# A change to a kernel

A Trainium2 kernel in raw Bass. Each change is traced through the code before it is run; then its result is given, and at the end why.

## The inputs

From the reference program:

~~~python
D_MODEL = 1024
BATCH = 1
SEQ = 256
DEPTH = 4
N_MIXERS = 3
HEAD_DIM = 64
N_HEADS = 12
MIX_WIDTH = N_HEADS * HEAD_DIM
N_MEM = 256
N_MEM_HEADS = 4
MEM_WIDTH = N_MEM_HEADS * HEAD_DIM
ROPE_DIM = HEAD_DIM // 4
ROPE_THETA = 500000.0
POS_OFFSET_RANGE = 8192
IDX_HEADS = 8
IDX_DIM = 64
TOPK_MAX = 256
QBLOCK_A = 64
DIL_PAIRS = ((128, 1), (512, 4), (2048, 16))
B_GROUP_HEADS = 4
B_V_DIM = MIX_WIDTH // B_GROUP_HEADS
MOBA_BLOCK = 256
MOBA_TOPK = 3
QBLOCK_C = 16
D_FF = -(-8 * D_MODEL // (3 * 256)) * 256
ALPHA = (2 * DEPTH) ** 0.25
BETA = (8 * DEPTH) ** -0.25
LN_EPS = 1e-5
WIDTH_A = 3 * MIX_WIDTH + IDX_HEADS * IDX_DIM + IDX_HEADS + IDX_DIM + MEM_WIDTH
WIDTH_BC = 3 * MIX_WIDTH + MEM_WIDTH
DEPTH_2 = 2
RW_HEADS = 8
RW_HEAD = 64
RW_DIM = RW_HEADS * RW_HEAD
RW_LORA_W = 64
RW_LORA_A = 64
RW_LORA_G = 128
RW_SPLITS = [RW_DIM, 2 * RW_DIM, 3 * RW_DIM, 3 * RW_DIM + RW_LORA_W,
             3 * RW_DIM + RW_LORA_W + RW_LORA_A]
SG_GROUPS = 4
SG_CHUNK = 128
def setup_inputs(seed=0):
    out = dict(first_inputs(seed))
    for name, value in second_inputs(seed + 1).items():
        if name != "x":
            out[name + "_2"] = value
    return out
def setup_inputs(seed=0):
    import zlib
    import numpy as np
    out = dict(_drawn_inputs(seed))
    spreads = {}
    factors = {'mem_ln_g': 8.0,
     'mem_ln_b': 5.239,
     'idx_kn_g': 6.04,
     'idx_kn_b': 8.0,
     'rw_w2_2': 8.0,
     'rw_a0_2': 2.786,
     'rw_k_k_2': 6.945,
     'rw_k_a_2': 4.851,
     'rw_gn_g_2': 8.0,
     'rw_gn_b_2': 8.0,
     'sg_ln_g_2': 8.0,
     'sg_ln_b_2': 8.0,
     'mla_q_norm_2': 8.0,
     'mla_kv_norm_2': 8.0,
     'moe_b_group_2': 8.0,
     'moe_b_expert_2': 8.0}
    for name, (base, spread) in spreads.items():
        noise = np.random.default_rng([zlib.crc32(name.encode()), seed]).standard_normal(out[name].shape)
        drawn = base * np.exp(spread * noise) if base else spread * noise
        out[name] = jnp.asarray(drawn.astype(out[name].dtype))
    for name, factor in factors.items():
        out[name] = (out[name] * factor).astype(out[name].dtype)
    return out
~~~

## The kernel

This version passes the check below. Parts that the changes do not touch are left out, as marked.

~~~python
import math
from contextlib import ExitStack, contextmanager
import numpy as np
import concourse.bass as bass
from concourse import mybir
ALU = mybir.AluOpType
ACT = mybir.ActivationFunctionType
AX = mybir.AxisListType
F32 = mybir.dt.float32
I32 = mybir.dt.int32
U32 = mybir.dt.uint32
P = 128
D = 1024
SEQ = 256
NT = SEQ // P
KD = D // P
# ... lines 17 to 27 left out
WIDTH_A = 3 * MIX + IDX_HEADS * DH + IDX_HEADS + DH + MEM_HEADS * DH
WIDTH_BC = 3 * MIX + MEM_HEADS * DH
# ... lines 30 to 44 left out
XA_HEADS = 4
# ... lines 46 to 61 left out
FIRST_CHUNKS = (((2304, 512), (2816, 328), (0, 512), (512, 512), (1024, 512), (1536, 512), (2048, 256)), BC_CHUNKS, BC_CHUNKS)
# ... lines 63 to 78 left out
    lo = ROUTER_CONST + CONST_AT[name][0] - CONST_AT["numbers"][0]
# ... lines 80 to 111 left out
class Tally:
    def __init__(self, sem, ahead=0):
        self.sem = sem
        self.n = -ahead
        self.turn = None
    def skip(self, k=1):
        self.n += k
    def next(self, k=1):
        self.n += k
        return self.value()
    def due(self):
        self.n += 1
        return self.turn is not None or self.n > 0
    def value(self):
        if self.turn is None:
            return self.n
        i, per = self.turn
        assert self.n > 0
        return i * per + self.n
@contextmanager
def rounds(eng, count, per):
    first = {t: t.n for t in per}
    with eng.Fori(0, count) as i:
# ... lines 135 to 137 left out
        for t, k in per.items():
            assert t.n - first[t] == k, (t.sem, t.n - first[t], k)
# ... lines 140 to 143 left out
def build(nc, A, out):
    ctx = ExitStack()
    with ctx:
        def sem(name):
            return ctx.enter_context(nc.semaphore(name))
        def psum(name, banks):
            return ctx.enter_context(nc.psum_tensor(name, [P, banks, 512], F32))
        ring = ctx.enter_context(nc.sbuf_tensor("ring", [P, RING, SLOT], F32))
        x = ctx.enter_context(nc.sbuf_tensor("x", [P, NT, D], F32))
        ident = ctx.enter_context(nc.sbuf_tensor("ident", [P, P], F32))
        causal = ctx.enter_context(nc.sbuf_tensor("causal", [P, NT, SEQ], F32))
        small = ctx.enter_context(nc.sbuf_tensor("small", [P, 128], F32))
# ... lines 156 to 169 left out
        xT = at(0, KD, SEQ)
        mixT = at(2048, KD, SEQ)
        memT = at(4096, KD, SEQ)
        PROJ = 6144
# ... lines 174 to 180 left out
        ATT = QKT + 21 * SEQ + NT * 512
        S1 = at(ATT, 2, NT, 1, SEQ)
        Pn = at(ATT + 3072, 2, NT, SEQ)
        PT = at(ATT + 4096, 2, NT, SEQ)
# ... lines 185 to 259 left out
        xa_v = at(PROJ, NT, D)
        xa_qT = at(PROJ + 2048, KD, SEQ)
        xa_kT = at(16128, KD, SEQ)
# ... lines 263 to 267 left out
        negmax = small[:, 64:68].rearrange("p (b t) -> p b t", b=2)
        rowsum = small[:, 68:72].rearrange("p (b t) -> p b t", b=2)
# ... lines 270 to 278 left out
        lin = psum("lin", 4)
        trp = psum("trp", 2)
        sco = psum("sco", 2)
        slot_full = [sem(f"slot_full{s}") for s in range(RING)]
        slots_used = sem("slots_used")
        x_loaded, input_loaded = sem("x_loaded"), sem("input_loaded")
        proj_done = sem("proj_done")
        tr_full, tr_done = sem("tr_full"), sem("tr_done")
# ... lines 287 to 293 stand in the diff
        pair_logits, pair_maxima, pair_exps = sem("pair_logits"), sem("pair_maxima"), sem("pair_exps")
        pair_turned, pair_PT_done = sem("pair_turned"), sem("pair_PT_done")
        pair_summed, pair_stored = sem("pair_summed"), sem("pair_stored")
# ... lines 297 to 330 left out
            lo = t * (P if causal_pair else SEQ)
            return slice(lo, lo + (P * (t + 1) if causal_pair else SEQ))
        def turned_columns(k, causal_pair):
# ... lines 334 to 339 stand in the diff
            return slice(lo, lo + 3 * n) if g is None else slice(lo + n * g, lo + n * g + n)
        UNIT_ITEMS = [(u, g) for u in range(2) for g in range(3)]
        UNIT_ORDER = (0, 1, 2, 6, 7, 3, 4, 5)
        block = ctx.enter_context(nc.Block())
        @block.sync
        def _(sp):
            free = Tally(slots_used, ahead=RING)
            place = [0]
            def slot():
                if free.due():
                    sp.wait_ge(slots_used, free.value())
# ... lines 351 to 353 left out
            def load(s, lo, hi, src):
                dst = ring[:, s, lo:hi]
                if len(src.shape) == 3:
                    dst = dst.rearrange("p (k n) -> p k n", k=src.shape[1])
                sp.dma_start(dst, src).then_inc(slot_full[s], 16)
# ... lines 359 to 367 left out
            def load_units_out(w):
                def halves(s, u, c):
                    for e in range(2):
                        src = w[384 * u + 192 * e:384 * u + 192 * e + 192, c:c + 512].rearrange("(j r) n -> r j n", r=64)
                        place_at = UNIT_ORDER.index(3 * u) % 4
                        dst = ring[64 * e:64 * e + 64, s, 512 * place_at:512 * (place_at + 3)].rearrange("p (j n) -> p j n", j=3)
                        sp.dma_start(dst, src).then_inc(slot_full[s], 16)
# ... lines 375 to 398 left out
            def load_moe(layer):
# ... lines 400 to 413 left out
                with rounds(sp, PAIRS, {free: RING}) as i:
                    first, second = [list(pieces(i * 2 + n, "(p k) n -> p k n")) for n in range(2)]
# ... lines 416 to 422 left out
                with sp.If(overflow):
                    sp.wait_ge(slots_used, place[0])
                    with rounds(sp, EXPERTS, {t_added: 1}) as i:
                        sp.wait_ge(rest_added[layer], t_added.next())
                        for n, src in enumerate(pieces(i, "(k p) n -> p k n")):
                            dst = ring[:, n, :].rearrange("p (k n) -> p k n", k=src.shape[1])
                            sp.dma_start(dst, src).then_inc(rest_loaded[layer], 16)
# ... lines 430 to 433 left out
            sp.dma_start(ident[:, :], const("ident")).then_inc(x_loaded, 16)
# ... lines 435 to 529 left out
        def _(pe):
            full = [Tally(s) for s in slot_full]
            place = [0]
            t_proj = Tally(proj_done, ahead=2)
# ... lines 534 to 542 stand in the diff
            t_y = Tally(y_added)
            t_taken = Tally(y_taken)
            t_selected, t_out = Tally(selected), Tally(pair_out)
            t_gm = Tally(gm_done, ahead=2)
# ... lines 547 to 553 stand in the diff
                place[0] += 1
                pe.wait_ge(slot_full[s], full[s].next(16 * loads))
                return s
# ... lines 557 to 559 left out
            def mm(o, lhsT, rhs, start=True, stop=True):
                return nc.tensor.matmul(o, lhsT, rhs, start=start, stop=stop)
            def output_linear(srcT, free_slots=0, between=None, order=tuple(range(KD)), stored=None, placed=tuple(range(KD)), loads=1):
                w = []
                waited = set()
                for t in range(NT):
                    done = 0
                    if t == NT - 1 and between is not None:
                        between()
                    for c in range(2):
                        for i, b in enumerate(order):
                            if t == 0 and i % 4 == 0:
                                w.append(ring[:, slot(loads), :].rearrange("p (k n) -> p k n", k=4))
                            if t == NT - 1 and done == 10:
                                x_columns(0)
                            if stored is not None and b not in waited:
                                pe.wait_ge(*stored[b])
                                waited.add(b)
                            j = placed.index(b)
                            last = mm(lin[:, 2 * t + c, :], srcT[:, b, t * P:(t + 1) * P], w[2 * c + j // 4][:, j % 4, :],
                                      start=i == 0, stop=i == KD - 1)
                            done += 1
                            if free_slots:
                                last.then_inc(slots_used, 1)
                                free_slots -= 1
                            if t == NT - 1 and i % 4 == 3:
                                last.then_inc(slots_used, 1)
                    if t == 0:
                        last.then_inc(pe_for_vec, 1)
            def even_lin():
                lin_items[0] += lin_items[0] % 2
            def linear_by_tile(srcT, K, widths, between, told_apart=False):
# ... lines 592 to 594 left out
                for i, n in enumerate(widths):
                    pair = 2 * (lin_items[0] % 2)
                    lin_items[0] += 1
                    if t_proj.due():
                        pe.wait_ge(proj_done, t_proj.value())
# ... lines 600 to 617 left out
            def linear_chunk(srcT, K, n, after_each=None):
                kt = K // P
                per = min(4, kt)
                pair = 2 * (lin_items[0] % 2)
                lin_items[0] += 1
                if t_proj.due():
                    pe.wait_ge(proj_done, t_proj.value())
# ... lines 625 to 638 left out
            def next_memory_kv(between):
                even_lin()
                pair = 2 * (lin_items[0] % 2)
                lin_items[0] += 1
                if t_proj.due():
                    pe.wait_ge(proj_done, t_proj.value())
                for half in range(2):
                    w = ring[:, slot(), :].rearrange("p (k n) -> p k n", k=4)
                    for t in range(NT):
# ... lines 648 to 650 left out
                        if half == 1 and t == 0:
                            between()
                last.then_inc(slots_used, 1)
            def transposes(pieces, free_slots=0):
                b = tr_items[0] % 2
                tr_items[0] += 1
                if t_tr.due():
                    pe.wait_ge(tr_done, t_tr.value())
                for j, src in enumerate(pieces):
                    ins = nc.tensor.transpose(trp[0:src.free_size(), b, j * P:(j + 1) * P], src, ident[:, :])
# ... lines 661 to 666 left out
            def memory_columns():
                for t in range(NT):
                    pe.wait_ge(ln_done, t_ln.next())
                    for b in range(0, KD, 4):
                        transposes([memrows[:, t, (b + j) * P:(b + j + 1) * P] for j in range(4)], 1 if t == NT - 1 and b == 0 else 0)
            def x_columns(t, free_slots=0):
                pe.wait_ge(ln_done, t_ln.next())
                for b in range(0, KD, 4):
# ... lines 675 to 717 stand in the diff
                def logits(i):
                    j = base + i
                    parts, _, causal_pair = pairs[i]
# ... lines 721 to 723 left out
                    for t in range(NT):
                        c = logit_columns(t, causal_pair)
                        for n in range(len(parts[0])):
                            for e in range(2):
                                qT, kT = parts[e][n]
                                last = mm(logit_bank(j, e)[:, c], qT[:, t * P:(t + 1) * P], kT[:, 0:c.stop - c.start],
                                          start=n == 0, stop=n == len(parts[0]) - 1)
# ... lines 731 to 743 left out
                def values(i):
                    j = base + i
                    _, v, causal_pair = pairs[i]
                    pe.wait_ge(pair_PT_done, 2 * j + 2)
                    if j >= 2:
                        pe.wait_ge(pair_stored, j - 1)
                    if i == 0 and banks_free is not None:
                        banks_free()
                    bank = lin[:, 2 + j % 2, :]
                    for at_column, weights in ((0, v), (SEQ, None)):
                        for k in range(NT):
                            c = turned_columns(k, causal_pair)
                            lo = at_column + SEQ - (c.stop - c.start)
                            for e in range(2):
                                last = mm(bank[64 * e:64 * e + 64, lo:at_column + SEQ], weights[e][k] if weights else ones[:, :],
                                          pair_PT[j % 2][:, e, c], start=k == 0, stop=k == NT - 1)
                    last.then_inc(pair_summed, 1)
# ... lines 761 to 763 left out
                pe.wait_ge(proj_done, t_proj.n + 2)
# ... lines 765 to 812 left out
            def ffn():
                def gate_and_up(u):
                    gate, up = slot(), slot()
                    for f in range(2):
                        if t_gu_free.due():
                            pe.wait_ge(h_done, t_gu_free.value())
# ... lines 819 to 834 left out
                for u in range(FFN_UNITS):
                    gate_and_up(u)
                    if u == 0:
                        pe.wait_ge(proj_done, t_proj.n + 2)
# ... lines 839 to 854 left out
                for u in held:
                    for f in range(2):
                        if u == held[-1] and f == 1:
# ... lines 858 to 864 stand in the diff
                    if t_proj.due():
                        pe.wait_ge(proj_done, t_proj.value())
                    w = []
                    for _ in range(2):
                        w.append(ring[:, slot(), :].rearrange("p (k n) -> p k n", k=4))
                    for blk in range(4):
# ... lines 871 to 876 stand in the diff
                            if blk == 3 and k % 4 == 3:
                                last.then_inc(slots_used, 1)
            def mixer_ab():
                def held_chunk(n, per, t, w):
                    if t_proj.due():
                        pe.wait_ge(proj_done, t_proj.value())
                    lin_items[0] += 1
                    if not w:
                        w += [ring[:, slot(), 0:per * n].rearrange("p (k n) -> p k n", k=per) for _ in range(KD // per)]
                    for k in range(KD):
                        last = mm(lin[:, t, 0:n], xT[:, k, t * P:(t + 1) * P], w[k // per][:, k % per, :], start=k == 0, stop=k == KD - 1)
                    last.then_inc(lin_full, 1)
                even_lin()
                linear_by_tile(xT, D, (512, 512), lambda: x_columns(1, 1), True)
# ... lines 891 to 918 left out
                w, values = [], []
# ... lines 920 to 942 left out
                for t in range(NT):
# ... lines 944 to 950 left out
                    for h in range(RW_HEADS):
                        r = slice(64 * (h % 2), 64 * (h % 2) + 64)
                        if t_gm.due():
                            pe.wait_ge(gm_done, t_gm.value())
# ... lines 955 to 1038 left out
            def mla():
                def pair_of_banks():
                    pair = 2 * (lin_items[0] % 2)
                    lin_items[0] += 1
                    if t_proj.due():
                        pe.wait_ge(proj_done, t_proj.value())
                    return pair
                def columns_of_heads(w, width, first, free_slots=0):
                    for c in range(2):
                        pair = pair_of_banks()
# ... lines 1049 to 1067 left out
                pair = pair_of_banks()
# ... lines 1069 to 1076 left out
                for c in range(2):
                    pair = pair_of_banks()
# ... lines 1079 to 1094 left out
                first = attend_pairs(pairs)
                output_linear(mixT, stored={b: (pair_stored, first + 1 + b) for b in range(KD)})
            def memory_attention(layer):
                if layer == 0:
                    even_lin()
                    linear_columns(memT, 2, lambda: x_columns(1, 2))
                    linear(memT, D, D)
                else:
                    next_memory_kv(lambda: x_columns(1, 2))
# ... lines 1104 to 1116 stand in the diff
                w = ring[:, s, 0:KD * 36].rearrange("p (k n) -> p k n", k=KD)
                for t in range(NT):
                    if t == 1:
# ... lines 1120 to 1122 left out
                    for k in range(KD):
                        mm(o, xT[:, k, t * P:(t + 1) * P], w[:, k, :], start=k == 0, stop=False)
# ... lines 1125 to 1206 left out
                with pe.If(overflow):
                    pe.wait_ge(y_added, t_y.value())
# ... lines 1209 to 1231 left out
            for layer in range(FIRST_LAYERS):
                kind = kind_of(layer)
                proj = projA if kind == 0 else projBC
                width = WIDTH_A if kind == 0 else WIDTH_BC
# ... lines 1236 to 1259 left out
                def index_scores():
                    await_transposes()
                    for t in range(NT):
                        for h in range(0, IDX_HEADS, 4):
                            for step in range(2):
                                for o in range(2):
                                    if step == 0:
                                        if t_dots.due():
                                            pe.wait_ge(dots_done, t_dots.value())
# ... lines 1269 to 1290 left out
                elif kind == 1:
                    linear_chunk(xT, D, widths[3])
                    sequence_heads()
                    pe.wait_ge(proj_done, t_proj.n + 2)
                    memory_heads()
                    score_units()
                else:
                    linear_chunk(xT, D, widths[3])
                    linear_chunk(xT, D, widths[4])
                    pe.wait_ge(proj_done, t_proj.n + 1)
# ... lines 1301 to 1307 left out
                if kind == 1:
                    hold(1)
                    turn_unit(0)
                    pe.wait_ge(proj_done, t_proj.n + 2)
                    pe.wait_ge(unit_masked, len(UNIT_ITEMS))
                    first = attend_pairs(mem_pairs, lambda: unit_values(0, lin[:, 2:4, :], proj), lambda: pe.wait_ge(unit_stored, 1))
                    turn_unit(1)
                    unit_values(1, sco[:, :, :], proj)
                    output_linear(mixT, 1, order=UNIT_ORDER, placed=UNIT_ORDER, loads=3,
                                  stored={b: (unit_stored, b // 3 + 1) if b < 6 else (pair_stored, first + b - 5) for b in range(KD)})
                else:
                    first = attend_pairs(mem_pairs + pairs, last_chunk)
                    output_linear(mixT, 0, order=(0, 1, 2, 3, 6, 7, 4, 5),
                                  stored={b: (pair_stored, first + 1 + (b + 2 if b < 6 else b - 6)) for b in range(KD)})
# ... lines 1322 to 1358 left out
        def _(act):
            used = Tally(slots_used)
            t_tr, t_smax, t_pt, t_pv = Tally(tr_full), Tally(smax_done), Tally(pt_full), Tally(pv_full)
# ... lines 1362 to 1373 left out
            def evacuate_chunks(K, chunks, dst):
                for lo, n in chunks:
                    act.wait_ge(slots_used, used.next(max(1, K // 512)))
                    pair = 2 * (lin_items[0] % 2)
                    lin_items[0] += 1
                    proj_items[0] += 1
                    nc.scalar.activation(dst[:, :, lo:lo + n], lin[:, pair:pair + 2, 0:n],
                                         ACT.Copy).then_inc(proj_done, 1)
            def evacuate_transposes(dst, rows=P, scale=1.0):
# ... lines 1383 to 1387 left out
                nc.scalar.activation(dst, trp[0:rows, b, 0:n].rearrange("p (a b) -> p a b", a=shape[1]),
                                     ACT.Copy, scale=scale).then_inc(tr_done, 1)
# ... lines 1390 to 1395 left out
            def attend_pairs(kinds, between=None):
                base, count = pairs_done[0], len(kinds)
                pairs_done[0] += count
                def exps(i, e):
                    j, causal_pair = base + i, kinds[i]
                    act.wait_ge(pair_maxima, 2 * j + e + 1)
                    if not causal_pair and j >= 3:
                        act.wait_ge(pair_turned, 2 * (j - 3) + 2)
                    for t in range(NT):
                        c = logit_columns(t, causal_pair)
                        p = pair_P[j % 3][:, e, c]
                        last = nc.scalar.activation(p, p if causal_pair else logit_bank(j, e)[:, c], ACT.Exp, bias=pair_max[:, j % 3, e, t:t + 1],
                                                    scale=-1.0 if causal_pair else 1.0)
                    last.then_inc(pair_exps, 1)
                def turned(i, e):
# ... lines 1411 to 1415 left out
                    nc.scalar.activation(pair_PT[j % 2][:, e, 0:n], trp[:, e, 0:n], ACT.Copy).then_inc(pair_PT_done, 1)
                for e in range(2):
                    exps(0, e)
                if between is not None:
                    between()
                for i in range(count):
                    for e in range(2):
                        if i + 1 < count:
                            exps(i + 1, e)
                        turned(i, e)
            def unit_exponents(u):
                act.wait_ge(unit_maxima, u + 1)
                for e in range(2):
                    for t in range(NT):
                        p = unit_P[u][:, e, unit_columns(t)]
                        last = nc.scalar.activation(p, p, ACT.Exp, bias=unit_max[:, u, e, t:t + 1], scale=-1.0)
                last.then_inc(unit_exps, 1)
            def unit_turns(u):
                if u:
                    act.wait_ge(unit_summed, u)
# ... lines 1436 to 1465 stand in the diff
                        if f == 0:
                            act.wait_ge(gu_full, t_gu.next())
                        else:
                            act.wait_ge(slots_used, used.next(2))
                        if t_h.due():
                            act.wait_ge(h_done, t_h.value())
# ... lines 1472 to 1475 left out
            def mixer_ab():
                even_lin()
                for lo, n in (AB_GATE, AB_UNIT):
                    act.wait_ge(lin_full, t_lin.next())
                    pair = 2 * (lin_items[0] % 2)
                    lin_items[0] += 1
                    proj_items[0] += 1
                    nc.scalar.activation(p_ab[:, :, lo:lo + n], lin[:, pair:pair + 2, 0:n], ACT.Gelu_apprx_tanh).then_inc(proj_done, 1)
                evacuate_transposes(wmT)
                def held_chunk(which, t):
# ... lines 1486 to 1489 left out
                    nc.scalar.activation(p_ab[:, t, lo:lo + n], lin[:, t, 0:n], ACT.Copy).then_inc(proj_done, 1)
                def shift(which):
                    lo, n = AB_MIXED[which]
                    dst = shifted[which]
                    act.wait_ge(proj_done, proj_items[0])
                    act.dma_start(dst[16:P, :, :], p_ab[15:P - 1, :, lo:lo + n]).then_inc(shift_loaded[which], 16)
                    act.dma_start(dst[1:16, :, :], p_ab[0:15, :, lo:lo + n]).then_inc(shift_loaded[which], 16)
                    act.dma_start(dst[0:1, 1, :], p_ab[P - 1:P, 0, lo:lo + n]).then_inc(shift_loaded[which], 16)
# ... lines 1498 to 1511 left out
                def exponents(t):
# ... lines 1513 to 1517 left out
                    nc.scalar.activation(rw_pexc, lin[:, 2, :], ACT.Exp).then_inc(exps_done, 1)
                    nc.scalar.activation(rw_decay[:, t, :, :].rearrange("p a b -> p (a b)"), sco[:, t, 0:8], ACT.Exp).then_inc(act_for_vec, 1)
                def shift_values(t):
                    lo, n = AB_VALUES
                    act.wait_ge(proj_done, proj_items[0])
# ... lines 1523 to 1537 left out
                for t in range(NT):
                    for pair in range(4):
                        evacuate_transposes(rwT[:, pair, :, :])
# ... lines 1541 to 1543 left out
                    nc.scalar.activation(rw_Z, lin[:, 2, :], ACT.Copy)
                    nc.scalar.activation(rw_Y0, lin[:, 3, :], ACT.Copy)
                    for level in range(1, 6):
                        for g in range(2):
                            act.wait_ge(pe_for_act, t_pe.next())
                            nc.scalar.activation(rw_T1[:, 4 * g:4 * g + 4, :].rearrange("p h k -> p (h k)"), lin[:, g, :], ACT.Copy).then_inc(act_for_pe, 1)
                    act.wait_ge(pe_for_act, t_pe.next())
                    nc.scalar.activation(rw_WT.rearrange("p a b -> p (a b)"), lin[:, 0, :], ACT.Copy).then_inc(act_for_pe, 1)
                    for half in range(2):
                        rs = slice(64 * half, 64 * half + 64)
                        act.wait_ge(pe_for_act, t_pe.next())
                        nc.scalar.activation(rw_SA[rs, :, :], lin[rs, 2:4, 0:256], ACT.Copy, scale=-1.0).then_inc(act_for_pe, 1)
                evacuate_transposes(mixT[:, 0:4, 0:P])
# ... lines 1557 to 1570 stand in the diff
                    pair = 2 * (lin_items[0] % 2)
                    lin_items[0] += 1
                    proj_items[0] += 1
                    src = lin[:, pair:pair + 2, :]
                    if dst.shape[1] == 4:
                        src = src.rearrange("p a (b c) -> p (a b) c", b=2)
                    nc.scalar.activation(dst, src, ACT.Copy, scale=scale).then_inc(proj_done, 1)
                evacuate_linear(D, MLA_IN, mla_p)
                evacuate_columns(xa_kT, (1,))
# ... lines 1580 to 1588 left out
                for b in range(0, 8, 2):
                    evacuate_transposes(mlaT[:, 17 + b:19 + b, :], scale=96 ** -0.5)
                evacuate_transposes(mlaT[:, 16:17, :])
                attend_pairs([True] * (MLA_HEADS // 2))
            def memory_attention(layer):
                even_lin()
# ... lines 1595 to 1602 stand in the diff
                    last = nc.scalar.activation(moe_x[:, t, :, :, :], x[:, t, :].rearrange("p (h f k) -> p h k f", h=2, k=4), ACT.Copy)
                last.then_inc(x_ordered, 1)
                act.wait_ge(vec_for_act, t_vec.next())
                for t in range(NT):
                    nc.scalar.activation(hot[:, t, 0:GROUPS], logits36[:, t, 0:GROUPS], ACT.Exp, bias=router[:, t, 8:9],
                                         accum_out=router[:, t, 9:10])
                    last = nc.scalar.activation(router[:, t, 11:12], router[:, t, 10:11], ACT.Exp)
                last.then_inc(act_for_vec, 1)
                banks = [tr_items[0] % 2, 1 - tr_items[0] % 2]
                def gathered():
                    for half in range(2):
                        act.wait_ge(tr_full, t_tr.next())
                        nc.scalar.activation(rowsT[:, 4 * half:4 * half + 4, :].rearrange("p a b -> p (a b)"), trp[:, banks[half], :],
                                             ACT.Copy).then_inc(tr_done, 1)
                gathered()
                with rounds(act, PAIRS, {t_tr: 4, used: RING}):
# ... lines 1619 to 1622 left out
                    nc.scalar.activation(pair_hT.rearrange("p a b -> p (a b)"), trp[:, banks[0], :], ACT.Copy).then_inc(tr_done, 1)
                    act.wait_ge(tr_full, t_tr.next())
                    nc.scalar.activation(spreadT.rearrange("p a b -> p (a b)"), trp[:, banks[1], 0:NT * P], ACT.Copy).then_inc(tr_done, 1)
                    gathered()
                    act.wait_ge(slots_used, used.next(4))
                    nc.scalar.activation(pair_y, lin[:, 0:2, :].rearrange("p a b -> p (a b)"), ACT.Copy).then_inc(pair_out, 1)
# ... lines 1629 to 1638 left out
            for layer in range(FIRST_LAYERS):
                kind = kind_of(layer)
                proj = projA if kind == 0 else projBC
                chunks = FIRST_CHUNKS[kind]
# ... lines 1643 to 1659 left out
                if kind == 0:
# ... lines 1661 to 1665 left out
                    for n in range(NT * IDX_HEADS // 2):
                        act.wait_ge(dots_full, t_dots.next())
                        if t_added.due():
                            act.wait_ge(score_added, t_added.value())
# ... lines 1670 to 1700 left out
            for layer in range(SECOND_LAYERS):
# ... lines 1702 to 1713 left out
                columns(xT)
                moe(layer)
                if layer + 1 < SECOND_LAYERS:
                    even_lin()
                    evacuate_columns(xa_kT, (0,))
                    used.skip(1)
                    columns(xT)
# ... lines 1721 to 1723 left out
        def _(pool):
# ... lines 1725 to 1732 left out
        @block.vector
        def _(dve):
            used = Tally(slots_used)
# ... lines 1736 to 1747 stand in the diff
            t_combined, t_selection = Tally(combined), Tally(selection_used)
            root_items = [0]
            pairs_done = [0]
# ... lines 1751 to 1753 left out
            def passed(n, loads=1):
                for _ in range(n):
# ... lines 1756 to 1763 left out
            def ask_root(v, op, c, scale=None):
                b, n = root_items[0] % 2, v.shape[1]
                root_items[0] += 1
                if scale is None:
                    V.tensor_scalar(root_in[:, b, 0:n], v, c, None, op).then_inc(root_asked, 1)
                else:
                    V.tensor_scalar(root_in[:, b, 0:n], v, scale, c, ALU.mult, op).then_inc(root_asked, 1)
# ... lines 1771 to 1775 left out
            def normalise(rows, t, s, dst=None):
                dst = rows if dst is None else dst
# ... lines 1778 to 1784 left out
                V.scalar_tensor_tensor(dst[:, t, :], rows[:, t, :], mean_var[:, t, 0:1], ring[:, s, 0:D], ALU.subtract, ALU.mult).then_inc(dve_step, 1)
# ... lines 1786 to 1801 left out
            def rotate(heads, cos, sin, half, scratch=rope_tmp, dst=None):
                dst = heads if dst is None else dst
# ... lines 1804 to 1815 left out
            def mask_units(masks):
                n = 0
                for u in range(2):
# ... lines 1819 to 1829 left out
                    V.tensor_reduce(unit_max[:, u, :, :].rearrange("p e t -> p (e t)"), unit_maxes.rearrange("p g x -> p x g"), AX.X, ALU.min).then_inc(unit_maxima, 1)
                    dve.wait_ge(unit_maxima, u + 1)
                add_groups(1)
            def add_groups(u):
                dve.wait_ge(unit_exps, u + 1)
                first, second, third = [[unit_P[u][:, :, unit_columns(t, g)] for t in range(NT)] for g in range(3)]
# ... lines 1836 to 1850 left out
            def attend_pairs(masks, blocks, between=None):
                base, count = pairs_done[0], len(masks)
                pairs_done[0] += count
                def maxima(i):
                    j, mask = base + i, masks[i]
                    dve.wait_ge(pair_logits, j + 1)
                    if j >= 3:
                        dve.wait_ge(pair_turned, 2 * (j - 3) + 2)
                    for e in range(2):
                        if mask is None:
                            ins = V.tensor_reduce(pair_max[:, j % 3, e, :], logit_bank(j, e).rearrange("p (t k) -> p t k", t=NT), AX.X, ALU.max,
                                                  negate=True)
                        else:
                            for t in range(NT):
                                c = logit_columns(t, True)
                                ins = V.tensor_tensor_reduce(pair_P[j % 3][:, e, c], logit_bank(j, e)[:, c], mask[:, t, 0:P * (t + 1)], -1.0, -3 * MASKED,
                                                             ALU.add, ALU.min, pair_max[:, j % 3, e, t:t + 1])
                        ins.then_inc(pair_maxima, 1)
                def store(i):
                    j = base + i
                    bank = lin[:, 2 + j % 2, :]
                    dve.wait_ge(pair_summed, j + 1)
                    V.reciprocal(pair_rinv, bank[:, SEQ:2 * SEQ]).then_inc(dve_step, 1)
                    dve.wait_ge(dve_step, t_step.next())
                    V.tensor_tensor(mixT[:, blocks[i], :], bank[:, 0:SEQ], pair_rinv, ALU.mult).then_inc(pair_stored, 1)
                    dve.wait_ge(pair_stored, j + 1)
                maxima(0)
                if between is not None:
                    between()
                maxima(1)
                for i in range(count):
                    if i + 2 < count:
                        maxima(i + 2)
# ... lines 1884 to 1902 stand in the diff
                    if t_pt.due():
                        dve.wait_ge(pt_full, t_pt.value())
# ... lines 1905 to 1910 stand in the diff
                    for i, h in enumerate((0, 2, 1, 3, 4, 6, 5, 7)):
                        if i % 2 == 0:
# ... lines 1913 to 1923 left out
            def select_keys():
                for t in range(NT):
                    for _ in range(TOPK // 8):
# ... lines 1927 to 1941 left out
            def centre_and_scale(v, sq, n, eps):
                m = v.shape[1]
                s = stat8[:, 0, 0:m]
                V.tensor_reduce(s, v, AX.X, ALU.add).then_inc(dve_step, 1)
# ... lines 1946 to 1952 left out
                V.tensor_reduce(s, sq, AX.X, ALU.add).then_inc(dve_step, 1)
# ... lines 1954 to 1958 left out
            def mixer_ab():
# ... lines 1960 to 1987 left out
                dve.wait_ge(proj_done, t_proj.next())
# ... lines 1989 to 2005 left out
                dve.wait_ge(proj_done, t_proj.next())
# ... lines 2007 to 2202 left out
            def route():
# ... lines 2204 to 2267 left out
                e2, total, norm, first, second = [router[:, :, c:c + 1] for c in (11, 9, 12, 13, 14)]
# ... lines 2269 to 2383 left out
            for layer in range(FIRST_LAYERS):
# ... lines 2385 to 2397 left out
                if kind == 0:
                    dve.wait_ge(proj_done, t_proj.next(kv_ahead + 2))
# ... lines 2400 to 2423 left out
                    dve.wait_ge(proj_done, t_proj.next(3 + 1 - kv_ahead))
# ... lines 2425 to 2427 left out
                else:
                    dve.wait_ge(proj_done, t_proj.next(kv_ahead + 3))
# ... lines 2430 to 2447 left out
            for layer in range(SECOND_LAYERS):
# ... lines 2449 to 2454 left out
                if layer == 0:
                    passed(1 + 4)
# ... lines 2457 to 2463 stand in the diff
_INS = ["x", "mem", "positions", "mem_ln_g", "mem_ln_b", "w_in_a", "idx_kn_g", "idx_kn_b", "w_in_b", "w_in_c", "w_mem_kv",
        "w_out", "ln1_g", "ln1_b", "w_gate_up", "w_down", "ln2_g", "ln2_b", "mem_2", "ab_w_in_2", "ab_mu_2", "rw_w0_2",
        "rw_w2_2", "rw_a0_2", "rw_a2_2", "rw_g2_2", "rw_k_k_2", "rw_k_a_2", "rw_r_k_2", "rw_gn_g_2", "rw_gn_b_2",
# ... lines 2467 to 2487 left out
~~~

## The check

Each version is built for the chip and then run in the instruction-level simulator with its race detector on. The run must end, and the outputs must be finite and agree with the reference within bounds. A version can fail by a data race, a semaphore race, a deadlock, NaN or inf, wrong values, a read of memory that it has not written, or a refusal by the build. The simulator fills memory that was never written with NaN and refuses most reads of bytes that still belong to an earlier tile. The race detector takes semaphore waits and drains, with what follows from them, as order. Queue order serves between TensorE's matmuls and transposes, except in the row-tile case below; on another engine it does not order a compute instruction's write after an earlier compute instruction's read, whatever the distance. It also counts as data races, when nothing orders them, two engines on one PSUM bank and 32-partition quadrant, reads included; two matmuls from different row tiles of one tiling mode into one bank and quadrant; and two Pool instructions in which different Q7 cores both read or both write the same 16 partitions, the cores being counted from each operand's start partition. A wait on an engine's compute instruction covers its earlier compute instructions. Most reads of SBUF or PSUM bytes last written under another tensor's name are refused, padding included.

## Change 1, to the kernel above

~~~diff
--- before.py
+++ after.py
@@ -287,7 +287,7 @@
         ln_done = sem("ln_done")
         y_taken = sem("y_taken")
         rope_done = sem("rope_done")
-        logit_full, logit_free = sem("logit_full"), sem("logit_free")
+        logit_full = sem("logit_full")
         smax_done, exp_done, p_done = sem("smax_done"), sem("exp_done"), sem("p_done")
         pt_full, pt_done = sem("pt_full"), sem("pt_done")
         pv_full, pv_done = sem("pv_full"), sem("pv_done")
@@ -334,6 +334,8 @@
             return slice(k * SEQ, 384 if causal_pair and k else k * SEQ + SEQ)
         def logit_bank(j, e):
             return sco[:, e, :] if j % 2 == 0 else lin[:, e, :]
+        def cross_bank(h, b):
+            return sco[:, b, 0:SEQ] if h == XA_HEADS - 1 else lin[:, 2 * ((h + 1) % 2) + b, 0:SEQ]
         def unit_columns(t, g=None):
             n = P * (t + 1)
             lo = 3 * P * t
@@ -534,9 +536,9 @@
             t_tr = Tally(tr_done, ahead=2)
             t_ln = Tally(ln_done)
             t_rope = Tally(rope_done)
-            t_logit_free = Tally(logit_free, ahead=2)
+            t_exp = Tally(exp_done, ahead=2)
             t_p, t_pt = Tally(p_done), Tally(pt_done)
-            t_pv = Tally(pv_done, ahead=2)
+            t_pv = Tally(pv_done, ahead=4)
             t_dots = Tally(dots_done, ahead=2)
             t_h = Tally(h_done)
             t_gu_free = Tally(h_done, ahead=2)
@@ -547,7 +549,6 @@
             t_vec, t_act = Tally(vec_for_pe), Tally(act_for_pe)
             tr_items = [0]
             lin_items = [0]
-            logit_items = [0]
             pairs_done = [0]
             def slot(loads=1):
                 s = place[0] % RING
@@ -675,43 +676,30 @@
                     transposes([x[:, t, (b + j) * P:(b + j + 1) * P] for j in range(4)], free_slots if b == 0 else 0)
             def await_transposes():
                 pe.wait_ge(tr_done, tr_items[0])
-            def scores(parts):
-                for o in parts:
-                    b = logit_items[0] % 2
-                    logit_items[0] += 1
-                    if t_logit_free.due():
-                        pe.wait_ge(logit_free, t_logit_free.value())
-                    for t in range(NT):
-                        for n, (qT, kT) in enumerate(o):
-                            last = mm(sco[:, b, t * SEQ:(t + 1) * SEQ], qT[:, t * P:(t + 1) * P], kT,
-                                      start=n == 0, stop=n == len(o) - 1)
-                    last.then_inc(logit_full, 1)
-            def attend(units):
-                def values(h):
-                    pe.wait_ge(pt_done, t_pt.next())
-                    for blk, lo, width, v in units[h][1]:
-                        if lo == 0:
-                            if t_pv.due():
-                                pe.wait_ge(pv_done, t_pv.value())
-                        for k in range(NT):
-                            last = mm(lin[lo:lo + width, blk % 2, 0:SEQ], v[k], PT[:, h % 2, k, :],
-                                      start=k == 0, stop=k == NT - 1)
-                        if lo + width == P:
-                            last.then_inc(pv_full, 1)
-                for parts, _ in units[:2]:
-                    scores(parts)
-                for h in range(len(units)):
-                    pe.wait_ge(p_done, t_p.next())
-                    for t in range(NT):
-                        for k in range(NT):
-                            last = nc.tensor.transpose(trp[:, h % 2, k * SEQ + t * P:k * SEQ + (t + 1) * P],
-                                                       Pn[:, h % 2, t, k * P:(k + 1) * P], ident[:, :])
-                    last.then_inc(pt_full, 1)
-                    if h + 2 < len(units):
-                        scores(units[h + 2][0])
-                    if h > 0:
-                        values(h - 1)
-                values(len(units) - 1)
+            def cross_scores(h):
+                if t_exp.due():
+                    pe.wait_ge(exp_done, t_exp.value())
+                for t in range(NT):
+                    for b in range(2):
+                        last = mm(sco[:, h % 2, t * SEQ:(t + 1) * SEQ], xa_qT[:, 2 * h + b, t * P:(t + 1) * P], xa_kT[:, 2 * h + b, :],
+                                  start=b == 0, stop=b == 1)
+                last.then_inc(logit_full, 1)
+            def cross_turn(h):
+                pe.wait_ge(p_done, t_p.next())
+                for t in range(NT):
+                    for k in range(NT):
+                        last = nc.tensor.transpose(trp[:, h % 2, k * SEQ + t * P:k * SEQ + (t + 1) * P],
+                                                   Pn[:, h % 2, t, k * P:(k + 1) * P], ident[:, :])
+                last.then_inc(pt_full, 1)
+            def cross_values(h):
+                pe.wait_ge(pt_done, t_pt.next())
+                for b in range(2):
+                    if t_pv.due():
+                        pe.wait_ge(pv_done, t_pv.value())
+                    for k in range(NT):
+                        last = mm(cross_bank(h, b), xa_v[:, k, 256 * h + P * b:256 * h + P * b + P], PT[:, h % 2, k, :],
+                                  start=k == 0, stop=k == NT - 1)
+                    last.then_inc(pv_full, 1)
             def attend_pairs(pairs, between=None, banks_free=None):
                 base, count = pairs_done[0], len(pairs)
                 pairs_done[0] += count
@@ -858,7 +846,7 @@
                             x_columns(0)
                         last = products(u, rows[u], f, 1)
                     last.then_inc(slots_used, 1)
-            def linear_columns(srcT, chunks, between=None):
+            def linear_columns(srcT, chunks, between=None, inside=None):
                 for c in range(chunks):
                     pair = 2 * (lin_items[0] % 2)
                     lin_items[0] += 1
@@ -871,6 +859,8 @@
                         if c == 0 and blk == 3 and between is not None:
                             between()
                             pe.wait_ge(y_taken, t_taken.n)
+                        if c == 1 and blk == 2 and inside is not None:
+                            inside()
                         o = lin[:, pair + blk // 2, blk % 2 * SEQ:(blk % 2 + 1) * SEQ]
                         for k in range(KD):
                             last = mm(o, w[k // 4][:, k % 4, blk * P:(blk + 1) * P], srcT[:, k, :], start=k == 0, stop=k == KD - 1)
@@ -1104,13 +1094,22 @@
                     pe.wait_ge(y_taken, t_taken.n)
                     linear_chunk(memT, D, 512)
                 await_transposes()
-                linear_columns(xT, 2)
-                pe.wait_ge(proj_done, t_proj.n + 2)
-                attend([([[(xa_qT[:, 2 * h + b, :], xa_kT[:, 2 * h + b, :]) for b in range(2)]],
-                         [(2 * h + b, 0, P, [xa_v[:, k, 256 * h + P * b:256 * h + P * b + P] for k in range(NT)]) for b in range(2)])
-                        for h in range(XA_HEADS)])
-                pe.wait_ge(pv_done, t_pv.n + 2)
-                output_linear(mixT)
+                def first_scores():
+                    pe.wait_ge(proj_done, t_proj.n + 1)
+                    for h in range(2):
+                        cross_scores(h)
+                linear_columns(xT, 2, None, first_scores)
+                first = t_pv.n + 4
+                for h in range(0, XA_HEADS, 2):
+                    for n in range(2):
+                        cross_turn(h + n)
+                    if h == 0:
+                        pe.wait_ge(proj_done, t_proj.n + 2)
+                        for n in range(2):
+                            cross_scores(2 + n)
+                    for n in range(2):
+                        cross_values(h + n)
+                output_linear(mixT, stored={b: (pv_done, first + b + 1) for b in range(KD)})
             def moe(layer):
                 await_transposes()
                 s = slot(5)
@@ -1436,30 +1435,20 @@
                 for e in range(2):
                     act.wait_ge(unit_turned, 2 * u + e + 1)
                     nc.scalar.activation(unit_PT[:, e, 0:384], trp[:, e, 0:384], ACT.Copy).then_inc(unit_PT_done, 1)
-            def attend(n_units, blocks_after, first_block):
-                def exps(h):
-                    act.wait_ge(smax_done, t_smax.next())
-                    for t in range(NT):
-                        s = S1[:, h % 2, t, 0, :]
-                        last = nc.scalar.activation(s, s, ACT.Exp, bias=negmax[:, h % 2, t:t + 1],
-                                                    accum_out=rowsum[:, h % 2, t:t + 1])
-                    last.then_inc(exp_done, 1)
-                blocks = [first_block]
-                def outputs(h):
-                    while blocks[0] < blocks_after(h):
-                        act.wait_ge(pv_full, t_pv.next())
-                        nc.scalar.activation(mixT[:, blocks[0], :], lin[:, blocks[0] % 2, 0:SEQ], ACT.Copy).then_inc(pv_done, 1)
-                        blocks[0] += 1
-                exps(0)
-                for h in range(n_units):
-                    if h + 1 < n_units:
-                        exps(h + 1)
-                    act.wait_ge(pt_full, t_pt.next())
-                    nc.scalar.activation(PT[:, h % 2, :, :].rearrange("p k q -> p (k q)"), trp[:, h % 2, :],
-                                         ACT.Copy).then_inc(pt_done, 1)
-                    if h > 0:
-                        outputs(h - 1)
-                outputs(n_units - 1)
+            def cross_exponents(h):
+                act.wait_ge(smax_done, t_smax.next())
+                for t in range(NT):
+                    last = nc.scalar.activation(S1[:, h % 2, t, 0, :], sco[:, h % 2, t * SEQ:(t + 1) * SEQ], ACT.Exp, bias=negmax[:, h % 2, t:t + 1],
+                                                accum_out=rowsum[:, h % 2, t:t + 1])
+                last.then_inc(exp_done, 1)
+            def cross_turned(h):
+                act.wait_ge(pt_full, t_pt.next())
+                nc.scalar.activation(PT[:, h % 2, :, :].rearrange("p k q -> p (k q)"), trp[:, h % 2, :],
+                                     ACT.Copy).then_inc(pt_done, 1)
+            def cross_outputs(h):
+                for b in range(2):
+                    act.wait_ge(pv_full, t_pv.next())
+                    nc.scalar.activation(mixT[:, 2 * h + b, :], cross_bank(h, b), ACT.Copy).then_inc(pv_done, 1)
             def ffn():
                 for u in range(FFN_UNITS):
                     for f in range(2):
@@ -1557,14 +1546,14 @@
                 evacuate_transposes(mixT[:, 4:8, 0:P])
                 evacuate_transposes(mixT[:, 4:8, P:2 * P])
                 evacuate_transposes(mixT[:, 0:4, P:2 * P])
-            def evacuate_columns(dst, chunks):
+            def evacuate_columns(dst, chunks, scale=1.0):
                 for c in chunks:
                     act.wait_ge(slots_used, used.next(2))
                     pair = 2 * (lin_items[0] % 2)
                     lin_items[0] += 1
                     proj_items[0] += 1
                     nc.scalar.activation(dst[:, 4 * c:4 * c + 4, :].rearrange("p a b -> p (a b)"),
-                                         lin[:, pair:pair + 2, :].rearrange("p a b -> p (a b)"), ACT.Copy).then_inc(proj_done, 1)
+                                         lin[:, pair:pair + 2, :].rearrange("p a b -> p (a b)"), ACT.Copy, scale=scale).then_inc(proj_done, 1)
             def mla():
                 def evacuate_full(dst, scale=1.0):
                     act.wait_ge(lin_full, t_lin.next())
@@ -1595,8 +1584,19 @@
                 if layer == 0:
                     evacuate_columns(xa_kT, range(2))
                 evacuate_linear(D, D, xa_v)
-                evacuate_columns(xa_qT, range(2))
-                attend(XA_HEADS, lambda h: 2 * (h + 1), 0)
+                scale = (D // XA_HEADS) ** -0.5
+                evacuate_columns(xa_qT, (0,), scale)
+                for h in range(2):
+                    cross_exponents(h)
+                evacuate_columns(xa_qT, (1,), scale)
+                for h in range(0, XA_HEADS, 2):
+                    for n in range(2):
+                        cross_turned(h + n)
+                    if h == 0:
+                        for n in range(2):
+                            cross_exponents(2 + n)
+                    for n in range(2):
+                        cross_outputs(h + n)
             def moe(layer):
                 used.skip(1)
                 for t in range(NT):
@@ -1736,12 +1736,11 @@
             t_step = Tally(dve_step)
             t_proj = Tally(proj_done)
             t_act, t_pe = Tally(act_for_vec), Tally(pe_for_vec)
-            t_logit, t_logit_free = Tally(logit_full), Tally(logit_free)
+            t_logit = Tally(logit_full)
             t_exp, t_pt = Tally(exp_done), Tally(pt_full, ahead=2)
             t_dots, t_added = Tally(dots_done), Tally(score_added)
             t_gu, t_silu, t_h = Tally(gu_full), Tally(silu_done), Tally(h_done)
             t_root = Tally(root_done)
-            logit_items = [0]
             t_gm, t_gm_done = Tally(gm_full), Tally(gm_done)
             t_y = Tally(y_added)
             t_taken = Tally(y_taken)
@@ -1884,19 +1883,11 @@
                     if i > 0:
                         store(i - 1)
                 store(count - 1)
-            def attend(n_units, scale):
+            def cross_attention():
                 def maxima(h):
-                    bank = logit_items[0] % 2
-                    logit_items[0] += 1
                     dve.wait_ge(logit_full, t_logit.next())
-                    V.tensor_scalar(S1[:, h % 2, :, 0, :], sco[:, bank, :].rearrange("p (t k) -> p t k", t=NT), scale, None,
-                                    ALU.mult).then_inc(logit_free, 1)
-                    dve.wait_ge(logit_free, t_logit_free.next())
-                    V.tensor_reduce(negmax[:, h % 2, :], S1[:, h % 2, :, 0, :], AX.X, ALU.max, negate=True).then_inc(smax_done, 1)
-                maxima(0)
-                for h in range(n_units):
-                    if h + 1 < n_units:
-                        maxima(h + 1)
+                    V.tensor_reduce(negmax[:, h % 2, :], sco[:, h % 2, :].rearrange("p (t k) -> p t k", t=NT), AX.X, ALU.max, negate=True).then_inc(smax_done, 1)
+                def normalised(h):
                     dve.wait_ge(exp_done, t_exp.next())
                     V.reciprocal(rinv[:, h % 2, :], rowsum[:, h % 2, :]).then_inc(dve_step, 1)
                     dve.wait_ge(dve_step, t_step.next())
@@ -1905,6 +1896,11 @@
                     for t in range(NT):
                         last = V.tensor_scalar(Pn[:, h % 2, t, :], S1[:, h % 2, t, 0, :], rinv[:, h % 2, t:t + 1], None, ALU.mult)
                     last.then_inc(p_done, 1)
+                for h in range(0, XA_HEADS, 2):
+                    for n in range(2):
+                        maxima(h + n)
+                    for n in range(2):
+                        normalised(h + n)
             def score_keys(proj):
                 n = 0
                 for t in range(NT):
@@ -2457,7 +2453,7 @@
                     t_proj.skip(2)
                 passed(4 + 4)
                 t_proj.skip(2 + 2)
-                attend(XA_HEADS, (D // XA_HEADS) ** -0.5)
+                cross_attention()
                 passed(4)
                 add_and_normalise(ALPHA_2)
                 moe(layer)
~~~

### Trace

1. Hunks in order.
 - Semaphores: `logit_free` goes; `logit_full` stays.
 - `cross_bank(h, b)`: heads 0 and 2 use lin banks 2, 3; head 1 uses lin 0, 1; head 3 uses sco 0, 1, all columns 0:256.
 - PE tallies: `t_exp` on `exp_done` with ahead=2 replaces `t_logit_free`; `t_pv` goes from ahead=2 to ahead=4.
 - PE `scores`/`attend` become `cross_scores`, `cross_turn`, `cross_values` (sco, trp, `cross_bank`).
 - `linear_columns` gains `inside`, called at chunk 1, blk 2.
 - `memory_attention` on PE: scores 0 and 1 inside the q projection; `output_linear` with `stored`.
 - ACT: `cross_exponents` reads sco directly and writes S1; `cross_turned`; `cross_outputs`.
 - `evacuate_columns` gains `scale`; q is scaled by 256 ** -0.5.
 - DVE: `cross_attention` reduces sco directly into `negmax`; the scaled copy into S1 is gone.

2. Does the early score read an unfinished q? `t_proj` starts at -2 and `due()` adds one per item, so n + 2 counts every item issued. At chunk 1, blk 2, chunk 1 is already counted, so `pe.wait_ge(proj_done, t_proj.n + 1)` means all through chunk 0. `evacuate_columns(xa_qT, (0,), scale)` fills blocks 0..3. Heads 0 and 1 read blocks 2h+b = 0..3. The keys were evacuated under earlier `proj_done` counts. Heads 2 and 3 read blocks 4..7 only after `t_proj.n + 2`. Closed.

3. Can that inside wait hang? PE waits for ACT's chunk 0 evacuation, which needs two `slots_used` from chunk 0's blk 3, already issued. ACT then runs exponents 0 and 1, which need `smax_done` from DVE, which needs `logit_full` 1 and 2, produced inside chunk 1. PE finishes blk 2 and 3 without ACT, then ACT evacuates chunk 1. Next PE `cross_turn(0)` needs `p_done` 1, from exponent 0. Then the middle trip: PE scores 2, 3 then values 0, 1; ACT turned 0, 1, exponents 2, 3, outputs 0, 1; DVE maxima 2, 3, normalised 2, 3. Exponents 2 needs scores 2, which precede values in PE's order; values 0 needs turned 0, which precedes exponents in ACT's order. The last trip has turn 2, 3, values 2, 3 on PE against turned 2, 3, outputs 2, 3 on ACT. No cycle.

4. sco reuse. In the first cross-attention layer `t_exp` runs -1, 0, 1, 2: scores 2 waits `exp_done` >= 1 and scores 3 waits >= 2. ACT's exponent h is issued after `smax_done` of h, so DVE's read of that bank is covered too. In the next layer the values are 3, 4, 5, 6; head 0 waits for 3, already weaker than the `pv_done` waits PE made in `output_linear`. Simultaneous access: DVE on bank 1 while ACT reads bank 0, or PE writes the other; reader pairs on the same bank are ordered by `smax_done`. The Trainium skill's PSUM page makes bank × quadrant the unit that must be kept apart, reads included; that holds here.

5. Does head 3's output overwrite logits in sco 0 and 1? `cross_values(3)` waits the fourth `pt_done`, ACT's copy after `pt_full` 4, after `p_done` 4, after `exp_done` 4. Those cover exponents 2 and 3 and the maxima behind them.

6. lin banks. Values 0 writes lin 2, 3, which held q chunk 1; `proj_done, t_proj.n + 2` stands before it. Values 1 writes lin 0, 1, evacuated as chunk 0. The parity holds: `even_lin`, then an even number of items, then pairs 0 and 2. With `t_pv` at -4: heads 0, 1 give -3..0, no wait; head 2 gives 1, 2, so lin 2 waits output (0,0) and lin 3 output (0,1); head 3 gives 3, 4.

7. The open question is `output_linear`: at t = 0, c = 0 it writes lin 0 after waiting only `pv_done >= first + 1`, while lin 0's reader is head 1's output, number first + 3. Head 3's two waits were for 3 and 4 (7 and 8 above its start in like manner next layer, where first = 8 and the waits are 11 and 12). So outputs of head 1 have landed before any output matmul. For lin 2 and 3, t = 1 comes after t = 0 has waited for all eight blocks, `first + 8`. `first = t_pv.n + 4` is 0, then 8, and block b is 2h+b, the order ACT stores in. Closed.

8. SBUF reuse with the removed waits. `rinv[:, 0]` is rewritten by head 2 on DVE after head 0's multiplies read it; queue order does not serve there. DVE waits `logit_full` 3 in `maxima(2)`; PE issued scores 2 after waiting `p_done` 1 and 2, so the multiplies are ordered. `negmax[:, 0]`: DVE rewrites after `exp_done` 1. `rowsum` and S1 slot 0: ACT rewrites after `smax_done` 3, a DVE instruction behind normalised 0 and 1, which covers their reads. `Pn`: the kept `t_pt` wait asks `pt_full` 1 for head 2. `PT` slot 0: `cross_turned(2)` waits `pt_full` 3, behind values 0 on PE. trp bank 0: turn 2 follows values 0, which waited `pt_done` 1.

9. S1 is now written by ACT while chunk 1 still runs. Could it hit xT, xa_qT or xa_kT? xT is at 0..2047, while S1 begins 6400 columns past QKT; QKT's definition is left out. The earlier version wrote S1 for heads 0 and 1 while q and k of heads 2 and 3 were still to be read, so S1 misses those; with QKT above PROJ it is clear of xT. Earlier users of the region on DVE, PE and ACT lie behind the logit_full and smax_done chain.

10. Legality and values. Exp from PSUM with a [P, 1] bias and `accum_out`, and Copy with a float scale, are ScalarE forms already in the kernel. tensor_reduce with `negate=True` on a PSUM bank appears in `attend_pairs`. Scaling q by 1/16 gives the same logits; both chunks get it, and key evacuations keep 1.0. Each score group closes (b = 0, 1) before the next start in its bank. The interrupted projection has no group open at blk 2.

11. trp after the attention: `x_columns(0)` inside `output_linear` writes trp after PE has waited all four `pt_done`. `output_linear` follows PE's wait for the sco readers too, so the next stage inherits free banks.

12. No fault emerges. The riskiest access is the first output matmul into lin 0 under a wait for only one block; `pe.wait_ge(pv_done, t_pv.value())` in `cross_values(3)` closes it. What remains uncertain lies in omitted lines, such as other users of the removed names. The forecast is a pass.

Verdict before the run: it passes the check (chance of passing: 88 in 100).

### Result

The version passed the check. It also gave the right result on a Trainium2 chip.

## Why change 1 passed

A near version failed with a data race:

~~~text
PsumBankConflict: PSUM bank conflict (core 0): Activation READ(lin) and the earlier PE WRITE(lin) both use PSUM bank 0, partitions 0-31, and nothing orders them: the earlier instruction is PE instruction #4218 and engine Activation is only synchronized with PE instructions through #4208.
Prior Instruction I-6143 :  PE Matmult wait:S[pv_done]>=4 out=[dt.float32@lin_set:[[2048, 128], [1, 512]]] in=[dt.float32@ring_set+7680:[[24576, 128], [1, 512]], dt.float32@arena_set+2816:[[25056, 128], [1, 128]]] start_tensor_calc=False stop_tensor_calc=False tile_size=(128, 128) tile_position=(0, 0) 
[cut]
~~~

From that version to this one:

~~~diff
--- before.py
+++ after.py
@@ -335,4 +335,6 @@
         def logit_bank(j, e):
             return sco[:, e, :] if j % 2 == 0 else lin[:, e, :]
+        def cross_bank(h, b):
+            return sco[:, b, 0:SEQ] if h == XA_HEADS - 1 else lin[:, 2 * ((h + 1) % 2) + b, 0:SEQ]
         def unit_columns(t, g=None):
             n = P * (t + 1)
@@ -696,5 +698,5 @@
                         pe.wait_ge(pv_done, t_pv.value())
                     for k in range(NT):
-                        last = mm(lin[:, 2 * (h % 2) + b, 0:SEQ], xa_v[:, k, 256 * h + P * b:256 * h + P * b + P], PT[:, h % 2, k, :],
+                        last = mm(cross_bank(h, b), xa_v[:, k, 256 * h + P * b:256 * h + P * b + P], PT[:, h % 2, k, :],
                                   start=k == 0, stop=k == NT - 1)
                     last.then_inc(pv_full, 1)
@@ -1447,5 +1449,5 @@
                 for b in range(2):
                     act.wait_ge(pv_full, t_pv.next())
-                    nc.scalar.activation(mixT[:, 2 * h + b, :], lin[:, 2 * (h % 2) + b, 0:SEQ], ACT.Copy).then_inc(pv_done, 1)
+                    nc.scalar.activation(mixT[:, 2 * h + b, :], cross_bank(h, b), ACT.Copy).then_inc(pv_done, 1)
             def ffn():
                 for u in range(FFN_UNITS):
~~~

The tightest place is the first output matmul into `lin[:, 0, :]`. `stored` makes it wait only for `first + 1`, so the reader of lin 0 must be finished by another wait. `cross_bank` puts head 1 in lin 0 and 1, read by outputs 3 and 4. `cross_values(3)` has already waited for those through `t_pv` (-4 ahead, so 3 and 4 in the first layer). Head 2 is in lin 2 and 3, which `output_linear` writes only at t = 1, after t = 0 has waited for all eight outputs. Head 3 is in sco.

In the near version `2 * (h % 2) + b` put head 2 in lin 0 and 1. Its message names a PE matmul into `lin` waiting `pv_done>=4`, with input at arena 2816, which is `mixT` (2048) plus 3 × 256: block 3 at t = 0. Four outputs cover heads 0 and 1 only. The unordered ACT read of bank 0 is likely head 2's first copy, output 5. The deciding rule, two engines on one bank and quadrant with nothing ordering them, is in the check, the PSUM page and the message.

The trace in hindsight. The forecast was right. Steps 6 and 7 decided it, with the waits for outputs 3 and 4 before any output matmul. Step 7's "7 and 8 above its start in like manner next layer" holds only when counted from `t_pv`, which stands at 4 when that layer starts; above `first` = 8 the waits 11 and 12 are 3 and 4. Its conclusion stands. Step 11 is false in saying that `output_linear` follows PE's wait for the sco readers: head 3's two copies read sco, and PE waits for them (`first + 7` and `first + 8`) only inside `output_linear`, at t = 0. The banks are still free for the next stage. Step 10's Exp with both a PSUM source and `accum_out` is printed only in parts, a PSUM source in `attend_pairs` and `accum_out` in the removed `exps`; the pass shows that the joined form is accepted. Step 6's parity rests partly on the left-out body of `linear`, and step 9's placement on the left-out `QKT`. The pass settles, for this run, the doubts about those placements and about other users of the removed names.

To carry over. When attention outputs move to PSUM banks that a following linear also writes and a full wait becomes per-block waits, list for each bank the last reader's semaphore value and check that some wait before the first overwriting matmul reaches it.
